# A change to a kernel

A Trainium2 kernel in raw Bass. Each change is traced through the code before it is run; then its result is given, and at the end why.

## The inputs

From the reference program:

~~~python
D_MODEL = 1024
BATCH = 1
SEQ = 256
DEPTH = 2
N_A_LAYERS = DEPTH // 2
N_B_LAYERS = DEPTH - N_A_LAYERS
EPS = 1e-6
NEG_INF = -1e30
GDN_QK_HEADS = 8
GDN_V_HEADS = 16
GDN_HEAD_DIM = 128
GDN_QK_DIM = GDN_QK_HEADS * GDN_HEAD_DIM
GDN_V_DIM = GDN_V_HEADS * GDN_HEAD_DIM
GDN_CONV_DIM = 2 * GDN_QK_DIM + GDN_V_DIM
GDN_IN_DIM = GDN_CONV_DIM + GDN_V_DIM + 2 * GDN_V_HEADS
GDN_CONV_WIDTH = 4
GDN_CHUNK = 64
SWA_Q_HEADS = 16
SWA_KV_HEADS = 4
SWA_GROUP = SWA_Q_HEADS // SWA_KV_HEADS
SWA_HEAD_DIM = 64
SWA_WINDOW = 128
SWA_BLOCK = 128
REL_BUCKETS = 32
REL_MAX_DISTANCE = 128
D_FF = 2816
FFN_CONV_WIDTH = 3
DEPTH_2 = 1
CHUNK = 64
Q_BLOCK = 128
GLA_HEADS = 4
GLA_DK = 128
GLA_DV = 256
GLA_LOWRANK = 16
GLA_GATE_TEMP = 16.0
MLA_HEADS = 8
MLA_Q_LORA = 384
MLA_KV_LORA = 256
MLA_NOPE = 128
MLA_ROPE = 64
MLA_V = 128
ROPE_THETA = 10000.0
D_FF_2 = ((8 * D_MODEL // 3 + 255) // 256) * 256
NORM_EPS = 1e-6
D_IN = sum(IN_SPLITS)
GLA_WIDTH = GLA_HEADS * GLA_DV
def setup_inputs(seed=0):
    out = dict(first_inputs(seed))
    for name, value in second_inputs(seed + 1).items():
        if name != "x":
            out[name + "_2"] = value
    return out
def setup_inputs(seed=0):
    import zlib
    import numpy as np
    out = dict(_drawn_inputs(seed))
    spreads = {}
    factors = {'kv_norm_w': 6.245,
     'b_norm_w': 8.0,
     'b_sinks': 15.092,
     'gla_norm_2': 27.816,
     'q_norm_2': 8.0,
     'kv_norm_2': 8.0,
     'b_gate_2': 8.0,
     'post_mix_norm_2': 3.307,
     'pre_ffn_norm_2': 3.408,
     'post_ffn_norm_2': 49.477,
     'b_a2_2': 3.87}
    for name, (base, spread) in spreads.items():
        noise = np.random.default_rng([zlib.crc32(name.encode()), seed]).standard_normal(out[name].shape)
        drawn = base * np.exp(spread * noise) if base else spread * noise
        out[name] = jnp.asarray(drawn.astype(out[name].dtype))
    for name, factor in factors.items():
        out[name] = (out[name] * factor).astype(out[name].dtype)
    return out
~~~

## The kernel

This version passes the check below. Parts that the changes do not touch are left out, as marked.

~~~python
from contextlib import ExitStack
import numpy as np
import concourse.bass as bass
from concourse import mybir
F32 = mybir.dt.float32
F32R = mybir.dt.float32r
I32 = mybir.dt.int32
ALU = mybir.AluOpType
ACT = mybir.ActivationFunctionType
AX = mybir.AxisListType
P = 128
SEQ, NT = 256, 2
D, KD = 1024, 8
UNIT = 1024
RING = 6
EPS = 1e-6
BIG = 1e30
VH = 16
QKH = 8
HD = 128
FF, NF = 2816, 22
AH, AHD = 16, 64
LEVELS = 7
GH, GDV = 4, 256
MH = 8
QL, KVL = 384, 256
BANDX = 383
PLAN = [("ba", 1), ("qkv", 32), ("z", 16), ("wout", 16), ("ffn0", 3 * NF), ("kv", 4), ("wq", 8), ("wo", 8),
# ... lines 29 to 35 left out
UNITS = _n
COLS = [("a_norm", 8), ("ffn0_norm", 8), ("kv_norm", 8), ("b_norm", 8), ("ffn1_norm", 8),
# ... lines 38 to 44 left out
NCOLS = _n
TABS = [("ident", 128), ("buckets", 384), ("ones", 128), ("tri", 128), ("future", 128), ("levels", LEVELS * 64),
# ... lines 47 to 51 left out
NTABS = _n
class Named(dict):
    def __getattr__(self, name):
        return self[name]
def unit(k, i=0):
    return Named(u=k + RING * i, q=k // RING + i, s=k % RING,
                           first=isinstance(i, int) and k + RING * i < RING)
def build(nc, x, stream, cols, tabs, rows, w_a2, rel_table, positions, out, band_scratch):
    with ExitStack() as ctx:
        def sb(name, shape, dt=F32):
            return ctx.enter_context(nc.sbuf_tensor(name, shape, dt))
        def sem(name):
            return ctx.enter_context(nc.semaphore(name))
        def sems(stage, names):
            return Named(**{n: sem(f"{stage}_{n}") for n in names.split()})
# ... lines 67 to 81 left out
        AREA = 19100
# ... lines 83 to 92 left out
        ps = [ctx.enter_context(nc.psum_tensor(f"bank{b}", [P, 512], F32)) for b in range(8)]
        def tabv(name):
            n = dict(TABS)[name]
            return tab[:, TAB[name]:TAB[name] + n]
        def colv(name, i=0, step=1):
            c = COL[name] + i
            return col[:, c:c + 1] if isinstance(c, int) else col[:, bass.ds(c, 1)]
# ... lines 100 to 102 left out
        def load_unit(sp, n):
            if not n.first:
                sp.wait_ge(lo_ready, n.u - RING + 1)
            src = stream[n.u] if isinstance(n.u, int) else stream[bass.ds(n.u, 1)].rearrange("a p c -> p (a c)")
            sp.dma_start(raw[:, n.s, :], src).then_inc(landed[n.s], 16)
        def round_unit(act, n):
            act.wait_ge(landed[n.s], 16 * n.q + 16)
            if not n.first:
                act.wait_ge(unit_done, n.u - RING + 1)
            act.activation(whi[:, n.s, :], raw[:, n.s, :], ACT.Copy).then_inc(hi_ready, 1)
        def rest_of_unit(pool, n):
            pool.wait_ge(hi_ready, n.u + 1)
            pool.tensor_tensor(wlo[:, n.s, :], raw[:, n.s, :], whi[:, n.s, :].bitcast(F32),
                               ALU.subtract).then_inc(lo_ready, 1)
        def refill(act, n):
            k = n if isinstance(n, Named) else unit(n)
            if isinstance(k.u, int) and k.u + RING >= UNITS:
                return
            round_unit(act, Named(u=k.u + RING, q=k.q + 1, s=k.s, first=False))
        def three(out_ap, a_hi, a_lo, b_hi, b_lo, start, stop):
            nc.tensor.matmul(out_ap, a_hi, b_hi, start=start, stop=False)
            nc.tensor.matmul(out_ap, a_hi, b_lo, start=False, stop=False)
            return nc.tensor.matmul(out_ap, a_lo, b_hi, start=False, stop=stop)
# ... lines 126 to 137 left out
        def tokens_still(pe, n, banks, slots, width, ah, al, first, last, halves_first=False):
            pe.wait_ge(lo_ready, n.u + 1)
            halves = len(banks[0])
            order = [(t, h) for t in range(NT) for h in range(halves)]
            if halves_first:
                order = [(t, h) for h in range(halves) for t in range(NT)]
            for t, h in order:
                tok = slice(t * P, t * P + P)
                for i, k in enumerate(slots):
                    w0 = (i * halves + h) * width
                    w = slice(w0, w0 + width)
                    mm = three(banks[t][h], ah[:, k, tok], al[:, k, tok], whi[:, n.s, w],
                               wlo[:, n.s, w], first and i == 0, last and i == len(slots) - 1)
            mm.then_inc(unit_done, 1)
        def chain(eng, name):
            s, n = sem(name), [0]
            def link(ins):
                n[0] += 1
                ins.then_inc(s, 1)
                eng.wait_ge(s, n[0])
            return link
# ... lines 159 to 161 left out
        def inverse_root(dve, y, w, n, eps, tmp):
            dve_link(dve.tensor_scalar(w, w, 1.0 / n, eps, ALU.mult, ALU.add))
            dve_link(dve.tensor_scalar(y.bitcast(I32), w.bitcast(I32), -0.5, float(0x5F3759DF), ALU.mult, ALU.add))
            for _ in range(3):
                dve_link(dve.tensor_tensor(tmp, y, w, ALU.mult))
                dve_link(dve.scalar_tensor_tensor(tmp, tmp, -0.5, y, ALU.mult, ALU.mult))
                dve_link(dve.scalar_tensor_tensor(y, tmp, 1.5, y, ALU.add, ALU.mult))
        def inverse_root_of_one(dve, y, w, n, eps, tmp):
            dve_link(dve.tensor_scalar(w, w, -0.5 / n, -0.5 * eps, ALU.mult, ALU.add))
            dve_link(dve.tensor_scalar(y.bitcast(I32), w.bitcast(I32), -0.5,
                                       float(0x5F3759DF - 0x400000 - 0x40000000), ALU.mult, ALU.add))
            for _ in range(3):
                dve_link(dve.scalar_tensor_tensor(tmp, w, y, y, ALU.mult, ALU.mult))
                dve_link(dve.scalar_tensor_tensor(y, tmp, 1.5, y, ALU.add, ALU.mult))
        TURNS = {"a": [("a_norm", 0)], "ffn0": [("ffn0_norm", 0)], "b": [("kv_norm", 0), ("b_norm", 8)],
                 "attn": [(None, 0)], "ffn1": [("ffn1_norm", 0)], "mix": [("pre_mix", 0)],
                 "gla": [("gla_norm", 0)], "mla": [(None, 8)], "mixed": [(None, 0)],
                 "ffn2": [("pre_ffn", 0)]}
        TR = sems("turn", "ready turned hi lo")
        TB, _i, _c = {}, 0, 0
        for _k, _v in TURNS.items():
            _c += 8 * len(_v)
            TB[_k] = Named(ready=4 * _i, halves_first=_k in ("attn", "gla", "mla", "mixed"), turned=4 * _i, split=_c - 8 * len(_v), done=_c)
            _i += 1
        def weight_of(name, k):
            return 1.0 if name is None else colv(name, k % 2 if name == "gla_norm" else k)
        def keep_clock(pe, bank, n):
            for _ in range(n // 4):
                pe.matmul(bank[:], ident, tab[:, 0:512], start=True, stop=True)
            for _ in range(n % 4):
                pe.matmul(bank[:, 0:P], ident, ident, start=True, stop=True)
        def turn_pe(pe, key, src, before=0, between=0, after=0):
            b = TB[key]
            keep_clock(pe, ps[7], before)
            order = [(t, pair) for t in range(NT) for pair in range(4)]
            if b.halves_first:
                order = [(t, pair) for pair in range(4) for t in range(NT)]
            for i, (t, pair) in enumerate(order):
                half = pair // 2
                if i == 4:
                    keep_clock(pe, ps[3], between)
                if pair % 2 == 0:
                    pe.wait_ge(TR.ready, b.ready + 1 + (2 * half + t if b.halves_first else 2 * t + half))
                for k in (2 * pair, 2 * pair + 1):
                    c = k % 2 * SEQ + t * P
                    mm = pe.transpose(ps[4 + pair][:, c:c + P], src[:, t, k * P:k * P + P], ident)
                if t == NT - 1:
                    mm.then_inc(TR.turned, 1)
            keep_clock(pe, ps[3], after)
        def split_of(key, copy=0):
            n = len(TURNS[key])
            return lambda k: TB[key].split + 2 * n * (k // 2) + 2 * copy + k % 2 + 1
        def turn_act(act, key):
            for pair in range(4):
                act.wait_ge(TR.turned, TB[key].turned + pair + 1)
                for name, slot in TURNS[key]:
                    for k in (2 * pair, 2 * pair + 1):
                        act.activation(xhi[:, slot + k, :], ps[4 + pair][:, k % 2 * SEQ:k % 2 * SEQ + SEQ],
                                       ACT.Copy, scale=weight_of(name, k)).then_inc(TR.hi, 1)
# ... lines 221 to 230 left out
        NORMS = {k: i for i, k in enumerate(["a", "ffn0", "b", "ffn1", "final", "mix", "post_mix",
                                             "ffn2", "post_ffn"])}
        squares, rescaled = sem("squares"), sem("rescaled")
        HALVES = [(t, h, slice(h * 512, h * 512 + 512)) for t in range(NT) for h in range(2)]
        def norm_act(act, key, ready, value, src=None):
            for i, (t, h, cols) in enumerate(HALVES):
                st = 8 * NORMS[key] + i
                act.wait_ge(ready, value(t, h))
                act.activation(scr[:, t, cols], src[t][h] if src else resid[:, t, cols], ACT.Square,
                               accum_out=stat[:, st:st + 1]).then_inc(squares, 1)
# ... lines 241 to 258 left out
        FS = {f: sems(f"ffn{f}", "first tap conv silu act hi lo resid") for f in range(3)}
# ... lines 260 to 262 left out
        ACC = [[ps[0][:], ps[1][:]], [ps[2][:], ps[3][:]]]
        def ffn_unit(f, j, i, what):
            b = BASE[f"ffn{f}"]
            if what == "down":
                return unit(b + 3 * j + 4 if j < NF - 1 else b + 3 * NF - 1, i)
            half = 0 if what == "gate" else 1
            return unit(b + half if j == 0 else b + 3 * j - 1 + half, i)
# ... lines 270 to 272 left out
            def up(j, i, reused):
                for half, what in enumerate(("gate", "val")):
                    if reused:
                        pe.wait_ge(bank_free, per_tile * (j - 2) + 2 * per_tile * i + (half + 1 if conv else 1))
                    weights_still(pe, ffn_unit(f, j, i, what), [ps[4 + j % 2 * 2 + half][:, 0:SEQ]], KD, 0,
                                  None if reused or j or half else split_of(f"ffn{f}"))
            def down(j, i, first=False, last=False):
                pe.wait_ge(s.lo, j + 2 * i + 1)
                p = j % 2
                tokens_still(pe, ffn_unit(f, j, i, "down"), ACC, [0], 512, fhi[:, p:p + 1, :],
                             flo[:, p:p + 1, :], first, last)
# ... lines 284 to 361 left out
        def add_residual(dve, last_unit, done):
            dve.wait_ge(unit_done, last_unit + 1)
            for t in range(NT):
                for h in range(2):
                    r = resid[:, t, h * 512:h * 512 + 512]
                    dve.tensor_tensor(r, r, ACC[t][h], ALU.add).then_inc(done, 1)
        CV = sems("qkv", "first tap conv silu square turned copied_v copied_k")
        GT = sems("gate", "copied ba exp absx logs g beta cum cum_copied")
# ... lines 370 to 389 left out
        Z = carve(_groups, 2, NT * 512)[0]
        gsc = sb("gsc", [P, 18 * 32])
        def gs(i, heads=16):
            return gsc[:, i * 32:i * 32 + 32].rearrange("p (t h) -> p t h", t=NT)
        BETA, G, GC, EGC, NEGC, DEC, RK, NK, BRK, RK2B, RKDEC, ROQ, SSQ, TMP, TMP2, OSS, ORS, NGC = range(18)
        def gates_copy(act):
            act.wait_ge(unit_done, BASE["ba"] + 1)
            act.activation(cba[0:32, :], ps[0][0:32, 0:SEQ], ACT.Copy).then_inc(GT.copied, 1)
            refill(act, BASE["ba"])
# ... lines 399 to 489 left out
            def copy_v(b):
                dve.wait_ge(CV.turned, b + 1)
                dve.tensor_copy(V[:, :, (b - 16) * P:(b - 15) * P],
                                ps[4 + b % 3][:, 0:SEQ].rearrange("p (t c) -> p t c", t=NT)).then_inc(CV.copied_v, 1)
# ... lines 494 to 518 left out
        DN = sems("delta", "setup decay mat init prod masked tpm updated flipped tt r1 vn1p vn1 o1p s1p s1 kqs r2 "
                  "vn2p vn2 o2p o squares normed cleared gated z_silu turned hi lo resid exps")
        XB_, YB_ = ((ps[0], ps[2]), (ps[4], ps[6])), ((ps[1], ps[3]), (ps[5], ps[7]))
        BOTH = [(m, t) for m in range(2) for t in range(NT)]
        def by_head(i, t, g):
            c = i * 32 + t * 16 + 4 * g
            return gsc[:, c:c + 4].unsqueeze(2).broadcast_to([P, 4, P])
        def scalar(i, t, h):
            c = i * 32 + t * 16 + h
            return gsc[:, c:c + 1]
        def heads(bank, n=P):
            return bank[:, 0:4 * n].rearrange("p (h c) -> p h c", h=4)
        def blocks(flat, s, half):
            return flat.rearrange("p (n two s) -> p n two s", two=2, s=s)[:, :, half, :]
        def flat(buf):
            return buf.rearrange("p h c -> p (h c)")
        def group_cols(x, t, g):
            return x[:, t, g * 512:g * 512 + 512].rearrange("p (h c) -> p h c", h=4)
        def slot_of(k):
            return (k + 8) % 16
        def delta_pe(pe):
            pe.wait_ge(CV.copied_v, 16)
            def flip(p, lv, i):
                m, t = BOTH[i]
                for h in range(4):
                    mm = pe.transpose(YB_[m][t][:, h * P:h * P + P], bufs[m][t].T[:, h, :], ident)
                mm.then_inc(DN.flipped, 1)
# ... lines 546 to 691 left out
            def refill_pair(pair):
                for k in (2 * pair, 2 * pair + 1):
                    refill(act, BASE["wout"] + k)
# ... lines 695 to 728 left out
            def pairs(i):
                return gs(i).rearrange("p t (h r) -> p t h r", r=2)
            def shared(i, q=0):
                return gs(i)[:, :, 8 * q:8 * q + 8].unsqueeze(3).broadcast_to([P, NT, 8, 2])
# ... lines 733 to 766 left out
                        else:
                            product = flat(b.Pm)
                            dve.wait_ge(DN.masked, p * LEVELS * 4 + i + 1)
                        left = blocks(flat(b.T), s, 0)
                        dve.tensor_tensor(left, left, blocks(product, s, 0), ALU.subtract).then_inc(DN.updated, 1)
                    if 1 <= lv <= 4:
                        m, t = BOTH[lv - 1]
                        v = group_cols(V, t, 2 * p + m)
                        dve.tensor_tensor(v, v, by_head(TMP, t, 2 * p + m), ALU.mult).then_inc(DN.r1, 1)
                for m, (b0, b1) in enumerate(bufs):
                    g = 2 * p + m
                    dve.wait_ge(DN.vn1p, g + 1)
                    dve_link(dve.tensor_tensor(b0.Pm, heads(XB_[m][0]), by_head(BRK, 0, g), ALU.mult))
                    dve.tensor_tensor(b0.T, b0.Pm, by_head(RKDEC, 0, g), ALU.mult).then_inc(DN.vn1, 1)
                for m, (b0, b1) in enumerate(bufs):
                    g = 2 * p + m
                    dve.wait_ge(DN.kqs, g + 1)
                    dve_link(dve.tensor_tensor(b1.Pm, heads(XB_[m][1]), by_head(NEGC, 1, g), ALU.mult))
                    dve.wait_ge(DN.r1, 4 * p + 4)
                    dve.tensor_tensor(b1.M, group_cols(V, 1, g), b1.Pm, ALU.add).then_inc(DN.r2, 1)
                    dve.wait_ge(DN.r2, g + 1)
                    dve_link(dve.tensor_tensor(b1.Pm, heads(YB_[m][1]), by_head(EGC, 1, g), ALU.mult))
                for m in range(2):
                    g = 2 * p + m
                    dve.wait_ge(DN.o1p, g + 1)
                    dve.tensor_tensor(group_cols(V, 0, g), heads(XB_[m][0]), by_head(ROQ, 0, g),
                                      ALU.mult).then_inc(DN.o, 1)
                for m, (b0, b1) in enumerate(bufs):
                    g = 2 * p + m
                    dve.wait_ge(DN.vn2p, g + 1)
                    dve.tensor_tensor(b0.T, heads(YB_[m][0]), by_head(BRK, 1, g), ALU.mult).then_inc(DN.vn2, 1)
                for m, (b0, b1) in enumerate(bufs):
                    g = 2 * p + m
                    dve.wait_ge(DN.o2p, g + 1)
                    dve_link(dve.tensor_tensor(b1.Pm, heads(XB_[m][1]), b1.Pm, ALU.add))
                    dve.tensor_tensor(group_cols(V, 1, g), b1.Pm, by_head(ROQ, 1, g), ALU.mult).then_inc(DN.o, 1)
            dve.wait_ge(DN.squares, 32)
            inverse_root(dve, gsc[:, ORS * 32:ORS * 32 + 32], gsc[:, OSS * 32:OSS * 32 + 32], HD, EPS, root_tmp[:])
            for c in range(4):
                for t in range(NT):
                    v = group_cols(V, t, c)
                    dve.tensor_tensor(v, v, by_head(ORS, t, c), ALU.mult).then_inc(DN.normed, 1)
            def split(pair):
                dve.wait_ge(DN.hi, pair + 1)
                s = slot_of(2 * pair)
                dve.scalar_tensor_tensor(xlo[:, s:s + 2, :].rearrange("p a b -> p (a b)"),
                                         ps[4 + pair % 4][:], colv("out_norm"),
                                         xhi[:, s:s + 2, :].rearrange("p a b -> p (a b)").bitcast(F32),
                                         ALU.mult, ALU.subtract).then_inc(DN.lo, 1)
            for c in range(4):
                for t in range(NT):
                    dve.wait_ge(DN.z_silu, 2 * c + t + 1)
                    dve.wait_ge(DN.normed, 2 * c + t + 1)
                    v = group_cols(V, t, c)
                    dve.tensor_tensor(v, v, Z[:, c % 2, t * 512:t * 512 + 512].rearrange("p (h c) -> p h c", h=4),
                                      ALU.mult).then_inc(DN.gated, 1)
                if c in (1, 2):
                    split(2 * c - 2)
                    split(2 * c - 1)
            for pair in range(4, 8):
                split(pair)
            add_residual(dve, BASE["wout"] + 15, DN.resid)
        AT = sems("attn", "scores maxed exps turned copied outs sunk total inverse")
        bias_, _o = carve(0, AH, SEQ)
        QT, _o = carve(_o, 8, SEQ)
        KT, _o = carve(_o, 2, SEQ)
        VN = carve(_o, NT, 4 * P)[0].rearrange("p t (g c) -> p t g c", g=4)
        _o += NT * 4 * P
        swa = Named(heads=AH, width=AHD, share=2, base=0, AO=carve(8192, NT, D)[0])
        swa["S"], _o = carve(12288, 3, 384)
        swa["PT"], _o = carve(_o, 2, 384)
        row_b_a2, _o = carve(15872, 512)
        row_final, _o = carve(_o, D)
        PARTS = (slice(0, P), slice(P, 384))
        att_stat = sb("att_stat", [P, 4 * 32])
        def att(i, n):
            return att_stat[:, i * 32:i * 32 + 2 * n].rearrange("p (h t) -> p h t", t=NT)
        def attention_pe(pe, a, scores, v):
            n, b = a.heads, a.base
            for j in range(n + 2):
                if j < n:
                    if j >= 2:
                        pe.wait_ge(AT.maxed, b + j - 1)
                    scores(j, ps[4 + j % 2]).then_inc(AT.scores, 1)
                h = j - 1
                if 0 <= h < n:
                    pe.wait_ge(AT.exps, b + h + 1)
                    if h >= 2:
                        pe.wait_ge(AT.copied, b + h - 1)
                    for c in range(3):
                        mm = pe.transpose(ps[6 + h % 2][:, c * P:c * P + P], a.S[:, h % 3, c * P:c * P + P], ident)
                    mm.then_inc(AT.turned, 1)
                h = j - 2
                if h >= 0:
                    pe.wait_ge(AT.copied, b + h + 1)
                    pt, c = a.PT[:, h % 2, :], h // a.share * P
                    o = [ACC[t][c // 512][:, c % 512:c % 512 + P] for t in range(NT)]
                    first, last = h % a.share == 0, h % a.share == a.share - 1
                    pe.matmul(o[0], pt[:, 0:P], v(h, 0), start=first, stop=last)
                    pe.matmul(o[1], pt[:, P:SEQ], v(h, 0), start=first, stop=False)
                    pe.matmul(o[1], pt[:, SEQ:384], v(h, 1), start=False, stop=last).then_inc(AT.outs, 1)
        def attention_act(act, a, extra):
            n, b = a.heads, a.base
            for j in range(n + 1):
                if j < n:
                    act.wait_ge(AT.maxed, b + j + 1)
                    for t in range(NT):
                        ins = act.activation(a.S[:, j % 3, PARTS[t]], a.S[:, j % 3, PARTS[t]], ACT.Exp,
                                             bias=att(0, n)[:, j, t:t + 1], accum_out=att(1, n)[:, j, t:t + 1])
                    ins.then_inc(AT.exps, 1)
                h = j - 1
                if h >= 0:
                    act.wait_ge(AT.turned, b + h + 1)
                    if h >= 2:
                        act.wait_ge(AT.outs, b + h - 1)
                    act.activation(a.PT[:, h % 2, :], ps[6 + h % 2][:, 0:384], ACT.Copy).then_inc(AT.copied, 1)
                if j == n // 2 + 1:
                    extra(0)
            extra(1)
        def attention_dve(dve, a, bias, least, extra):
            n, b = a.heads, a.base
            for j in range(n):
                dve.wait_ge(AT.scores, b + j + 1)
                if j >= 3:
                    dve.wait_ge(AT.turned, b + j - 2)
                for t in range(NT):
                    ins = dve.tensor_tensor_reduce(a.S[:, j % 3, PARTS[t]], ps[4 + j % 2][:, PARTS[t]], bias(j, t),
                                                   1.0, least(j), ALU.add, ALU.max,
                                                   accum_out=att(2, n)[:, j, t:t + 1])
                dve_link(ins)
                dve.tensor_scalar(att(0, n)[:, j, :], att(2, n)[:, j, :], -1.0, None, ALU.mult).then_inc(AT.maxed, 1)
                if j == n // 2 + 2:
                    attention_finish(dve, a, extra, 0)
            attention_finish(dve, a, extra, 1)
        def attention_finish(dve, a, extra, half):
            n, b, hs = a.heads, a.base, a.heads // 2
            own = slice(half * hs, half * hs + hs)
            dve.wait_ge(AT.exps, b + hs * (half + 1))
            extra(half)
            dve_link(dve.reciprocal(att(3, n)[:, own, :], att(1, n)[:, own, :]))
            dve.wait_ge(AT.outs, b + hs * (half + 1))
            for t in range(NT):
                dve.tensor_tensor(
                    a.AO[:, t, half * 512:half * 512 + 512].rearrange("p (h c) -> p h c", h=hs),
                    ACC[t][half].rearrange("p (h c) -> p h c", h=hs),
                    att(3, n)[:, own, t:t + 1].broadcast_to([P, hs, a.width]), ALU.mult).then_inc(TR.ready, 1)
        SW = sems("swa", "bias row_final row_b cleared copied resid")
        def swa_load(act):
            act.wait_ge(IN.band_out, 16)
            skewed = bass.AP(tensor=band_scratch.tensor, offset=band_scratch.offset + P - 1,
                             ap=[[BANDX, P], [P * 384, AH], [1, SEQ]])
            act.dma_start(bias_, skewed).then_inc(SW.bias, 16)
            act.dma_start(posi, positions.broadcast_to([P, SEQ])).then_inc(IN.pos, 16)
            act.dma_start(row_final, rows["final"].broadcast_to([P, D])).then_inc(SW.row_final, 16)
            act.dma_start(row_b_a2, rows["b_a2"].broadcast_to([P, 512])).then_inc(SW.row_b, 16)
        def swa_pe(pe):
            for b in range(2):
                weights_still(pe, unit(BASE["kv"] + b), [ps[b][:, 0:SEQ]], KD, 0, None if b else split_of("b"))
            for k in range(2):
                tokens_still(pe, unit(BASE["kv"] + 2 + k), [[ps[4][:, 0:SEQ]], [ps[5][:, 0:SEQ]]],
                             [4 * k + i for i in range(4)], SEQ, xhi, xlo, k == 0, k == 1)
            pe.wait_ge(TR.lo, TB["b"].done)
            for b in range(8):
                if b >= 2:
                    pe.wait_ge(SW.copied, b + 1 if b >= 4 else b - 1)
                weights_still(pe, unit(BASE["wq"] + b), [ps[(2 + b) % 4][:, 0:SEQ]], KD, 8)
            def scores(j, bank):
                half = slice(j % 2 * AHD, j % 2 * AHD + AHD)
                q, k = QT[half, j // 2, :], KT[half, j // 8, :]
                pe.matmul(bank[:, 0:P], q[:, 0:P], k[:, 0:P], start=True, stop=True)
                return pe.matmul(bank[:, P:384], q[:, P:SEQ], k, start=True, stop=True)
            def v(j, t):
                return VN[:, t, j // 8 * 2 + j % 2, :]
            pe.wait_ge(SW.copied, 12)
            attention_pe(pe, swa, scores, v)
            turn_pe(pe, "attn", swa.AO)
            for k in range(KD):
                pe.wait_ge(TR.lo, split_of("attn")(k))
                tokens_still(pe, unit(BASE["wo"] + k), ACC, [k], 512, xhi, xlo, k == 0, k == KD - 1)
        def swa_act(act):
            def copy(last, dst, bank, scale=1.0):
                act.wait_ge(unit_done, last + 1)
                act.activation(dst, ps[bank][:, 0:SEQ], ACT.Copy, scale=scale).then_inc(SW.copied, 1)
            for b in range(2):
                copy(BASE["kv"] + b, KT[:, b, :], b)
                refill(act, BASE["kv"] + b)
            refill(act, BASE["kv"] + 2)
            for t in range(NT):
                act.wait_ge(unit_done, BASE["kv"] + 4)
                act.wait_ge(SW.cleared, 1)
                for half in range(2):
                    ins = act.activation(
                        VN[:, t].rearrange("p (g two) c -> p g two c", two=2)[:, :, half, half * AHD:half * AHD + AHD],
                        ps[4 + t][:, 0:SEQ].rearrange("p (g two c) -> p g two c", g=2, two=2)[:, :, half, :], ACT.Copy)
                ins.then_inc(SW.copied, 1)
            refill(act, BASE["kv"] + 3)
            for b in range(8):
                copy(BASE["wq"] + b, QT[:, b, :], (2 + b) % 4, AHD ** -0.5)
                refill(act, BASE["wq"] + b)
            def sink_exps(half):
                own = att(2, AH)[:, half * 8:half * 8 + 8, :]
                act.wait_ge(AT.sunk, half + 1)
                act.activation(own, own, ACT.Exp).then_inc(AT.total, 1)
            attention_act(act, swa, sink_exps)
            turn_act(act, "attn")
            for k in range(KD):
                refill(act, BASE["wo"] + k)
        def swa_clear(dve):
            dve.memset(VN, 0.0).then_inc(SW.cleared, 1)
        def swa_dve(dve):
            sinks = small[:, 32:48]
            dve.wait_ge(SW.bias, 16)
            def sink_terms(half):
                own = slice(half * 8, half * 8 + 8)
                dve.tensor_tensor(att(2, AH)[:, own, :], att(0, AH)[:, own, :],
                                  sinks[:, own].unsqueeze(2).broadcast_to([P, 8, NT]), ALU.add).then_inc(AT.sunk, 1)
                dve.wait_ge(AT.total, half + 1)
                sums = att(1, AH)[:, own, :]
                dve_link(dve.tensor_tensor(sums, sums, att(2, AH)[:, own, :], ALU.add))
            attention_dve(dve, swa, lambda j, t: bias_[:, j, (P, 0)[t]:SEQ], lambda j: sinks[:, j:j + 1], sink_terms)
            turn_dve(dve, "attn")
            add_residual(dve, BASE["wo"] + KD - 1, SW.resid)
        MX = sems("mix", "w_a2 row_gate row_post row_ffn copied la_made la_x la_ln la suffix decays kdec "
                  "c_squares c_ready c_turned c_hi c_lo gates_in sigmoid kv state o o_squares up_copied "
                  "rope_made roped ya_used")
        GV, _o = carve(0, NT, D)
        GK, _o = carve(_o, NT, 512)
        GQT, _o = carve(_o, GH, SEQ)
        LA, _s1 = carve(_o, NT, 512)
        ST, _o = carve(_o, 2, GH * GDV)
        GG, _o = carve(_o, NT, D)
        GA, _o = carve(_o, NT, D)
        GB, _o = carve(_o, NT, D)
        OG, _t = carve(_o, NT, D)
        LT, _t = carve(_o, NT, 512)
        LX, _t = carve(_t, NT, 512)
        CQ, _o = carve(_t, NT, QL)
        CKV, _o = carve(_o, NT, KVL)
        XB, _o = carve(_o, SEQ)
        QN, _t = carve(0, MH, SEQ)
        KN, _t = carve(_t, MH, SEQ)
        VM, _t = carve(_t, NT, D)
        row_post, _t = carve(14336, D)
        row_ffn, _t = carve(_t, D)
        QP, _t = carve(16384, 4, SEQ)
        W_A2, _t = carve(17408, 512)
        KP, _t = carve(17920, SEQ)
        mla = Named(heads=MH, width=P, share=1, base=AH, S=swa.S, PT=swa.PT, AO=carve(6144, NT, D)[0])
        DC = att_stat[:, 0:16]
        OSQ, CSQ = att_stat[:, 32:48], att_stat[:, 64:72]
        CHUNKS = ("gk0", "gv0", "gv1", "gg0", "gg1", "gates0", "gates1", "gates2", "gates3")
        def block2_pe(pe):
            turn_pe(pe, "mix", scr, 50, 4, 4)
            for k in range(4):
                pe.wait_ge(TR.lo, split_of("mix")(2 * k + 1))
                tokens_still(pe, unit(BASE["cq"] + k), [[ps[t][:, 0:QL]] for t in range(NT)], [2 * k, 2 * k + 1],
                             QL, xhi, xlo, k == 0, k == 3)
            for k in range(2):
                tokens_still(pe, unit(BASE["ckv"] + k), [[ps[2 + t][:, 0:KVL]] for t in range(NT)],
                             [4 * k + i for i in range(4)], KVL, xhi, xlo, k == 0, k == 1)
            weights_still(pe, unit(BASE["x"]), [ps[4][:, 0:SEQ]], KD, 0)
            for h in range(GH):
                if h == 3:
                    pe.wait_ge(MX.copied, 5)
                weights_still(pe, unit(BASE["gq"] + h), [ps[(5, 6, 7, 4)[h]][:, 0:SEQ]], KD, 0)
            pe.wait_ge(MX.w_a2, 16)
            pe.wait_ge(MX.copied, 7)
            for t in range(NT):
                mm = pe.matmul(ps[5 + t][:], XB[0:16, t * P:t * P + P], W_A2[0:16, :], start=True, stop=True)
            mm.then_inc(MX.la_made, 1)
            for c, name in enumerate(CHUNKS):
                pair = c % 2 * 2
                if c <= 6:
                    pe.wait_ge(MX.copied, (2, 4, 11, 13, 15, 17, 19)[c])
                else:
                    pe.wait_ge(MX.gates_in, 2 * (c - 6))
                for k in range(4):
                    tokens_still(pe, unit(BASE[name[:-1]] + int(name[-1]) * 4 + k), [[ps[pair][:]], [ps[pair + 1][:]]],
                                 [2 * k, 2 * k + 1], 512, xhi, xlo, k == 0, k == 3)
                if c == 0:
                    pe.wait_ge(MX.la, 1)
                    pe.wait_ge(MX.copied, 8)
                    for t in range(NT):
                        pe.matmul(ps[5 + t][:], tabv("later"), LA[:, t, :], start=True, stop=True)
                        for h in range(GH):
                            i = (t * GH + h) * 2
                            mm = pe.matmul(ps[7][:, i:i + 2], LA[:, t, h * P:h * P + P],
                                           col[:, COL["chunk_of"]:COL["chunk_of"] + 2], start=True, stop=True)
                    mm.then_inc(MX.suffix, 1)
                if c == 3:
                    pe.wait_ge(MX.c_ready, 1)
                    pe.wait_ge(MX.decays, 2)
                    pe.wait_ge(MX.copied, 9)
                    for bank, src, ks in ((4, CQ, (0, 1)), (5, CQ, (2,)), (6, CKV, (0, 1))):
                        for i, k in enumerate(ks):
                            for t in range(NT):
                                mm = pe.transpose(ps[bank][:, i * SEQ + t * P:i * SEQ + t * P + P],
                                                  src[:, t, k * P:k * P + P], ident)
                        mm.then_inc(MX.c_turned, 1)
            pe.wait_ge(MX.c_lo, 5)
            pe.wait_ge(MX.kdec, 1)
            pe.wait_ge(MX.gates_in, 8)
            for c in range(2 * NT + 1):
                if c < 2 * NT:
                    t, half = c // 2, slice(c % 2 * 64, c % 2 * 64 + 64)
                    if c >= 2:
                        pe.wait_ge(MX.state, c - 1)
                    for h in range(GH):
                        mm = pe.matmul(ps[4 + c % 2 * 2 + h // 2][:, h % 2 * GDV:h % 2 * GDV + GDV],
                                       GK[half, t, h * P:h * P + P], GV[half, t, h * GDV:h * GDV + GDV],
                                       start=True, stop=True)
                    mm.then_inc(MX.kv, 1)
                c -= 1
                if c >= 0:
                    t, half = c // 2, slice(c % 2 * 64, c % 2 * 64 + 64)
                    pe.wait_ge(MX.state, c + 1)
                    for h in range(GH):
                        mm = pe.matmul(ACC[t][h // 2][half, h % 2 * GDV:h % 2 * GDV + GDV],
                                       GQT[:, h, c * 64:c * 64 + 64], ST[:, c % 2, h * GDV:h * GDV + GDV],
                                       start=True, stop=True)
                    mm.then_inc(MX.o, 1)
            for i in range(6):
                if i >= 4:
                    pe.wait_ge(MX.up_copied, i - 3)
                b = ps[4 + i % 4]
                weights_still(pe, unit(BASE["uq"] + i), [b[:, 0:SEQ], b[:, SEQ:512]], 3, 8)
            for i in range(2):
                pe.wait_ge(MX.up_copied, 4 + 2 * i)
                banks = (ps[6], ps[7]) if i == 0 else (ps[4], ps[5])
                weights_still(pe, unit(BASE["kn"] + i), [b[:, c:c + SEQ] for b in banks for c in (0, SEQ)], 2, 11)
            pe.wait_ge(TR.ready, TB["gla"].ready + 4)
            for i in range(2):
                tokens_still(pe, unit(BASE["vm"] + i), ACC, [11 + i], 512, xhi, xlo, i == 0, i == 1)
            pe.wait_ge(MX.up_copied, 10)
            turn_pe(pe, "gla", OG)
            pe.wait_ge(MX.up_copied, 14)
            for k in range(KD):
                pe.wait_ge(TR.lo, split_of("gla")(k))
                tokens_still(pe, unit(BASE["ogla"] + k), ACC, [k], 512, xhi, xlo, k == 0, k == KD - 1)
                if k == 2:
                    pe.wait_ge(TR.lo, TB["gla"].done)
                    for i in range(2):
                        pe.matmul(ps[4 + i][:], tabv("swap"), QP[:, 2 * i:2 * i + 2, :], start=True, stop=True)
                    pe.matmul(ps[6][:, 0:SEQ], tabv("dup")[64:P, :], XB[64:P, :], start=True, stop=True)
                    pe.matmul(ps[6][:, SEQ:512], tabv("dup_swap")[64:P, :], XB[64:P, :], start=True,
                              stop=True).then_inc(MX.rope_made, 1)
            pe.wait_ge(MX.roped, 1)
            def scores(h, bank):
                half = slice(h % 2 * 64, h % 2 * 64 + 64)
                for q, keys, cols in ((slice(0, P), slice(0, P), slice(0, P)),
                                      (slice(P, SEQ), slice(0, SEQ), slice(P, 384))):
                    pe.matmul(bank[:, cols], QN[:, h, q], KN[:, h, keys], start=True, stop=False)
                    mm = pe.matmul(bank[:, cols], QP[half, h // 2, q], KP[half, keys], start=False, stop=True)
                return mm
            pe.wait_ge(MX.ya_used, 4)
            attention_pe(pe, mla, scores, lambda h, t: VM[:, t, h * P:h * P + P])
            turn_pe(pe, "mla", mla.AO)
            for k in range(KD):
                pe.wait_ge(TR.lo, split_of("mla")(k))
                tokens_still(pe, unit(BASE["omla"] + k), ACC, [8 + k], 512, xhi, xlo, k == 0, k == KD - 1,
                             halves_first=True)
            turn_pe(pe, "mixed", GA)
            for k in range(KD):
                pe.wait_ge(TR.lo, split_of("mixed")(k))
                tokens_still(pe, unit(BASE["w2"] + k), ACC, [k], 512, xhi, xlo, k == 0, k == KD - 1)
            turn_pe(pe, "ffn2", scr, 50, 4, 4)
            ffn_pe(pe, 2, False)
        def block2_act(act):
            def copy(last, dst, bank, func=ACT.Copy, scale=1.0, done=MX.copied):
                act.wait_ge(unit_done, last + 1)
                act.activation(dst, bank, func, scale=scale).then_inc(done, 1)
            act.wait_ge(FS[1].resid, 1)
            act.dma_start(W_A2[0:16, :], w_a2).then_inc(MX.w_a2, 16)
            norm_act(act, "final", FS[1].resid, lambda t, h: 2 * t + h + 1)
            norm_act(act, "mix", rescaled, lambda t, h: 2 * t + h + 1)
            turn_act(act, "mix")
            act.dma_start(scr[:].rearrange("p t c -> p (t c)"),
                          rows["b_gate"].broadcast_to([P, 2 * D])).then_inc(MX.row_gate, 16)
            for name, n, dst, b0, width in (("cq", 4, CQ, 0, QL), ("ckv", 2, CKV, 2, KVL)):
                for k in range(n - 1):
                    refill(act, BASE[name] + k)
                for t in range(NT):
                    copy(BASE[name] + n - 1, dst[:, t, :], ps[b0 + t][:, 0:width])
                refill(act, BASE[name] + n - 1)
            copy(BASE["x"], XB, ps[4][:, 0:SEQ])
            refill(act, BASE["x"])
            for h in range(GH):
                copy(BASE["gq"] + h, GQT[:, h, :], ps[(5, 6, 7, 4)[h]][:, 0:SEQ], scale=float(P) ** -0.5)
                refill(act, BASE["gq"] + h)
            act.wait_ge(MX.copied, 4)
            for i, (src, width) in enumerate(((CQ, QL), (CKV, KVL))):
                for t in range(NT):
                    act.activation(LX[:, t, 0:width], src[:, t, :], ACT.Square,
                                   accum_out=CSQ[:, 2 * i + t:2 * i + t + 1]).then_inc(MX.c_squares, 1)
                act.wait_ge(MX.c_squares, 2 * i + 2)
            act.wait_ge(MX.la_x, 1)
            act_link(act.activation(LT, LA, ACT.Abs))
            act_link(act.activation(LT, LT, ACT.Exp, scale=-1.0))
            act.activation(LT, LT, ACT.Ln, bias=ones[:, 0:1]).then_inc(MX.la_ln, 1)
            def chunk(c):
                name = CHUNKS[c]
                last = BASE[name[:-1]] + int(name[-1]) * 4 + 3
                for k in range(3, 0, -1):
                    refill(act, last - k)
                half = int(name[-1]) * 512
                dst, func = {"gk": (GK, ACT.Copy), "gv": (GV, ACT.Copy), "gg": (GG, ACT.Silu)}.get(name[:-1], (None, None))
                if dst is not None:
                    for t in range(NT):
                        copy(last, dst[:, t, half:half + 512], ps[c % 2 * 2 + t][:], func)
                refill(act, last)
            chunk(0)
            act.wait_ge(MX.suffix, 1)
            for t in range(NT):
                ins = act.activation(LX[:, t, :], ps[5 + t][:], ACT.Exp, scale=1.0 / 16.0)
            ins.then_inc(MX.decays, 1)
            act.activation(DC, ps[7][:, 0:16], ACT.Exp, scale=1.0 / 16.0).then_inc(MX.decays, 1)
            chunk(1)
            chunk(2)
            chunk(3)
            i = 0
            for n, (bank, name, ks, slot) in enumerate(((4, "q_norm", (0, 1), 8), (5, "q_norm", (2,), 10),
                                                        (6, "kv2_norm", (0, 1), 11))):
                act.wait_ge(MX.c_turned, n + 1)
                for i, k in enumerate(ks):
                    act.activation(xhi[:, slot + i, :], ps[bank][:, i * SEQ:i * SEQ + SEQ], ACT.Copy,
                                   scale=colv(name, k)).then_inc(MX.c_hi, 1)
            for c in range(4, 9):
                chunk(c)
            act.wait_ge(MX.gates_in, 8)
            for g in (GA, GB):
                act.activation(g, g, ACT.Sigmoid).then_inc(MX.sigmoid, 1)
            for h in range(NT * GH):
                if h % GH == 0:
                    act.wait_ge(MX.o, 2 * (h // GH) + 2)
                t, q = h // GH, h % GH
                act.activation(scr[:, t, q * GDV:q * GDV + GDV], ACC[t][q // 2][:, q % 2 * GDV:q % 2 * GDV + GDV],
                               ACT.Square, accum_out=OSQ[:, h:h + 1]).then_inc(MX.o_squares, 1)
            for i in range(6):
                dst = QN[:, 2 * i:2 * i + 2, :] if i < 4 else QP[:, 2 * i - 8:2 * i - 6, :]
                copy(BASE["uq"] + i, dst, ps[4 + i % 4][:].rearrange("p (a b) -> p a b", a=2), scale=192.0 ** -0.5, done=MX.up_copied)
                refill(act, BASE["uq"] + i)
            for i in range(4):
                copy(BASE["kn"] + i // 2, KN[:, 2 * i:2 * i + 2, :],
                     ps[(6, 7, 4, 5)[i]][:].rearrange("p (a b) -> p a b", a=2), done=MX.up_copied)
                if i % 2:
                    refill(act, BASE["kn"] + i // 2)
            refill(act, BASE["vm"])
            for i in range(4):
                copy(BASE["vm"] + 1, VM[:, i // 2, i % 2 * 512:i % 2 * 512 + 512], ACC[i // 2][i % 2], done=MX.up_copied)
            refill(act, BASE["vm"] + 1)
            turn_act(act, "gla")
            for k in range(KD):
                refill(act, BASE["ogla"] + k)
            act.wait_ge(MX.rope_made, 1)
            act.dma_start(row_post, rows["post_mix"].broadcast_to([P, D])).then_inc(MX.row_post, 16)
            act.dma_start(row_ffn, rows["post_ffn"].broadcast_to([P, D])).then_inc(MX.row_ffn, 16)
            attention_act(act, mla, lambda half: None)
            turn_act(act, "mla")
            for k in range(KD):
                refill(act, BASE["omla"] + k)
            turn_act(act, "mixed")
            for k in range(KD):
                refill(act, BASE["w2"] + k)
            norm_act(act, "post_mix", unit_done, lambda t, h: BASE["ffn2"], ACC)
            norm_act(act, "ffn2", rescaled, lambda t, h: 5 + 2 * t + h)
            turn_act(act, "ffn2")
            ffn_act(act, 2, False)
            norm_act(act, "post_ffn", unit_done, lambda t, h: UNITS, ACC)
        def block2_dve(dve):
            dve.wait_ge(SW.row_final, 16)
            norm_dve(dve, "final", row_final)
            norm_dve(dve, "mix")
            turn_dve(dve, "mix")
            dve.wait_ge(MX.la_made, 1)
            dve.wait_ge(SW.row_b, 16)
            for t in range(NT):
                ins = dve.tensor_tensor(LA[:, t, :], ps[5 + t][:], row_b_a2, ALU.add)
            ins.then_inc(MX.la_x, 1)
            dve.wait_ge(MX.la_ln, 1)
            dve.scalar_tensor_tensor(LA, LA, 0.0, LT, ALU.min, ALU.subtract).then_inc(MX.la, 1)
            dve.wait_ge(MX.c_squares, 4)
            for i, (src, width) in enumerate(((CQ, QL), (CKV, KVL))):
                ss, r = CSQ[:, 2 * i:2 * i + 2], CSQ[:, 4 + 2 * i:6 + 2 * i]
                inverse_root(dve, r, ss, width, EPS, root_tmp[:, 0:2])
                for t in range(NT):
                    ins = dve.tensor_scalar(src[:, t, :], src[:, t, :], r[:, t:t + 1], None, ALU.mult)
            ins.then_inc(MX.c_ready, 1)
            dve.wait_ge(MX.decays, 1)
            dve.wait_ge(MX.copied, 11)
            dve.tensor_tensor(GK, GK, LX, ALU.mult).then_inc(MX.kdec, 1)
            n = 0
            for bank, name, ks, slot in ((4, "q_norm", (0, 1), 8), (5, "q_norm", (2,), 10), (6, "kv2_norm", (0, 1), 11)):
                n += len(ks)
                dve.wait_ge(MX.c_hi, n)
                for i, k in enumerate(ks):
                    dve.scalar_tensor_tensor(xlo[:, slot + i, :], ps[bank][:, i * SEQ:i * SEQ + SEQ], colv(name, k),
                                             xhi[:, slot + i, :].bitcast(F32), ALU.mult, ALU.subtract).then_inc(MX.c_lo, 1)
            dve.wait_ge(MX.row_gate, 16)
            for c in range(4):
                dve.wait_ge(unit_done, BASE["gates"] + 4 * c + 4)
                for t in range(NT):
                    dve.tensor_tensor((GA, GB)[c // 2][:, t, c % 2 * 512:c % 2 * 512 + 512],
                                      ps[(c + 1) % 2 * 2 + t][:], scr[:, c // 2, c % 2 * 512:c % 2 * 512 + 512],
                                      ALU.add).then_inc(MX.gates_in, 1)
            dve.wait_ge(MX.decays, 2)
            for c in range(2 * NT):
                dve.wait_ge(MX.kv, c + 1)
                if c >= 2:
                    dve.wait_ge(MX.o, c - 1)
                if c:
                    dve.wait_ge(MX.state, c)
                for h in range(GH):
                    new, old = (ST[:, i % 2, h * GDV:h * GDV + GDV] for i in (c, c + 1))
                    kv = ps[4 + c % 2 * 2 + h // 2][:, h % 2 * GDV:h % 2 * GDV + GDV]
                    i = (c // 2 * GH + h) * 2 + c % 2
                    if c == 0:
                        ins = dve.tensor_copy(new, kv)
                    else:
                        ins = dve.scalar_tensor_tensor(new, old, DC[:, i:i + 1], kv, ALU.mult, ALU.add)
                ins.then_inc(MX.state, 1)
            dve.wait_ge(MX.o_squares, 8)
            inverse_root(dve, OSQ[:, 8:16], OSQ[:, 0:8], GDV, EPS, root_tmp[:, 0:8])
            for half in range(2):
                for t in range(NT):
                    i = 8 + t * GH + half * 2
                    o = OG[:, t, half * 512:half * 512 + 512]
                    dve_link(dve.tensor_tensor(o.rearrange("p (h c) -> p h c", h=2),
                                               ACC[t][half].rearrange("p (h c) -> p h c", h=2),
                                               OSQ[:, i:i + 2].unsqueeze(2).broadcast_to([P, 2, GDV]), ALU.mult))
                    dve.tensor_tensor(o, o, GG[:, t, half * 512:half * 512 + 512], ALU.mult).then_inc(TR.ready, 1)
            turn_dve(dve, "gla")
            dve.wait_ge(MX.rope_made, 1)
            dve.wait_ge(IN.rope, 1)
            dve.wait_ge(IN.sin, 2)
            part = scr[:, 0, :].rearrange("p (a b) -> p a b", a=4)
            kpart = scr[:, 1, 0:SEQ]
            for i in range(2):
# ... lines 1304 to 1312 left out
            for t in range(NT):
                for half in range(2):
                    g = GA[:, t, half * 512:half * 512 + 512]
                    dve.tensor_tensor(g, g, ACC[t][half], ALU.mult).then_inc(MX.ya_used, 1)
            mask = tabv("chunk_mask")
            attention_dve(dve, mla, lambda h, t: mask[:, PARTS[t]], lambda h: -BIG, lambda half: None)
            turn_dve(dve, "mla")
            dve.wait_ge(unit_done, BASE["omla"] + KD)
            dve.wait_ge(MX.ya_used, 4)
            for half in range(2):
                for t in range(NT):
                    a, b = (g[:, t, half * 512:half * 512 + 512] for g in (GA, GB))
                    dve_link(dve.tensor_tensor(b, b, ACC[t][half], ALU.mult))
                    dve.tensor_tensor(a, a, b, ALU.add).then_inc(TR.ready, 1)
            turn_dve(dve, "mixed")
            dve.wait_ge(MX.row_post, 16)
            norm_dve(dve, "post_mix", row_post, ACC)
# ... lines 1330 to 1334 left out
        IN = sems("in", "tabs ident cols small pos rel x0 x1 band_ps band band_out sin scaled rope angle")
# ... lines 1336 to 1340 left out
        def load_x(sp):
            sp.dma_start(resid[:, 0, :], x[0:P, :]).then_inc(IN.x0, 16)
            sp.dma_start(resid[:, 1, :], x[P:SEQ, :]).then_inc(IN.x1, 16)
        def load_parameters(act):
            act.dma_start(tab[:, 0:512], tabs[:, 0:512]).then_inc(IN.ident, 16)
            act.dma_start(col[:], cols).then_inc(IN.cols, 16)
            act.dma_start(rel[0:32, :], rel_table).then_inc(IN.rel, 16)
            act.dma_start(small[:], rows["small"].broadcast_to([P, 48])).then_inc(IN.small, 16)
        def band_out(act):
            act.wait_ge(IN.band, 1)
            act.dma_start(band_scratch, band[0:16, :].unsqueeze(1).broadcast_to([16, P, 384])).then_inc(IN.band_out, 16)
        def rope_act(act):
            for n, dst in enumerate((sinT, cosT)):
                act.wait_ge(IN.angle, n + 1)
                act.activation(dst[:], dst[:], ACT.Sin).then_inc(IN.sin, 1)
        def start_pe(pe):
            pe.wait_ge(IN.ident, 16)
            pe.wait_ge(IN.rel, 16)
            pe.wait_ge(IN.scaled, 1)
            pe.matmul(ps[1][0:16, 0:BANDX], rel[0:33, :], tabv("buckets")[0:33, 0:BANDX], start=True,
                      stop=True).then_inc(IN.band_ps, 1)
        def start_dve(dve):
            dve.memset(rel[32:33, :], -BIG).then_inc(IN.scaled, 1)
            dve_link(dve.memset(band[0:16, :], 0.0))
            dve.wait_ge(IN.band_ps, 1)
            dve.tensor_copy(band[0:16, 0:BANDX], ps[1][0:16, 0:BANDX]).then_inc(IN.band, 1)
            dve.wait_ge(IN.cols, 16)
# ... lines 1368 to 1439 left out
        def _(pe):
            start_pe(pe)
            turn_pe(pe, "a", scr, 0, 4, 4)
            qkv_pe(pe)
            delta_pe(pe)
            turn_pe(pe, "ffn0", scr, 24, 4, 4)
            ffn_pe(pe, 0, True)
            turn_pe(pe, "b", scr, 24, 4, 4)
            swa_pe(pe)
            turn_pe(pe, "ffn1", scr, 24, 4, 4)
            ffn_pe(pe, 1, True)
            block2_pe(pe)
# ... lines 1452 to 1472 left out
def t5_buckets(dist):
    n = np.maximum(dist, 0)
    nf = np.maximum(n, 1).astype(np.float32)
    scale = np.float32(np.log(128 / 16))
    large = 16 + (np.log(nf / np.float32(16)) / scale * np.float32(16)).astype(np.int32)
    return np.where(n < 16, n, np.minimum(large, 31))
# ... lines 1479 to 1497 left out
def still(w, blocks_per_unit=1, pad_to=UNIT):
    kt, nb = w.shape[0] // P, w.shape[1] // P
    u = w.reshape(kt, P, nb // blocks_per_unit, blocks_per_unit, P).transpose(2, 1, 3, 0, 4)
    u = u.reshape(u.shape[0], P, -1)
    return np.pad(u, ((0, 0), (0, 0), (0, pad_to - u.shape[2])))
def moving(w, kts, width):
    kt, nc_ = w.shape[0] // P, w.shape[1] // width
    u = w.reshape(kt // kts, kts, P, nc_, width).transpose(3, 0, 2, 1, 4).reshape(-1, P, kts * width)
    return np.pad(u, ((0, 0), (0, 0), (0, UNIT - u.shape[2])))
def ffn_units(up_gate, up_val, down):
    g, v, d = still(up_gate), still(up_val), moving(down, 1, D)
    order = [g[0], v[0], g[1], v[1], d[0]]
    for j in range(2, NF):
        order += [g[j], v[j], d[j - 1]]
    return np.stack(order + [d[NF - 1]])
# ... lines 1513 to 1545 left out
    def by_partition(v):
        return v.reshape(-1, P).T
# ... lines 1548 to 1572 left out
def kernel(**inputs):
# ... lines 1574 to 1577 left out
    ap = {k: nc.dram_tensor(k, v.shape, mybir.dt.from_np(v.dtype), kind="ExternalInput").ap()
          for k, v in arrays.items()}
    out = nc.dram_tensor("out_0", (SEQ, D), F32, kind="ExternalOutput").ap()
    band_scratch = nc.dram_tensor("band_scratch", (AH, P, 384), F32).ap()
# ... lines 1582 to 1587 left out
~~~

## The check

Each version is built for the chip and then run in the instruction-level simulator with its race detector on. The run must end, and the outputs must be finite and agree with the reference within bounds. A version can fail by a data race, a semaphore race, a deadlock, NaN or inf, wrong values, a read of memory that it has not written, or a refusal by the build. The simulator fills memory that was never written with NaN and refuses most reads of bytes that still belong to an earlier tile.

## Change 1, to the kernel above

~~~diff
--- before.py
+++ after.py
@@ -939,7 +939,7 @@
                 return VN[:, t, j // 8 * 2 + j % 2, :]
             pe.wait_ge(SW.copied, 12)
             attention_pe(pe, swa, scores, v)
-            turn_pe(pe, "attn", swa.AO)
+            turn_pe(pe, "attn", swa.AO, 4)
             for k in range(KD):
                 pe.wait_ge(TR.lo, split_of("attn")(k))
                 tokens_still(pe, unit(BASE["wo"] + k), ACC, [k], 512, xhi, xlo, k == 0, k == KD - 1)
@@ -1120,12 +1120,12 @@
                 return mm
             pe.wait_ge(MX.ya_used, 4)
             attention_pe(pe, mla, scores, lambda h, t: VM[:, t, h * P:h * P + P])
-            turn_pe(pe, "mla", mla.AO)
+            turn_pe(pe, "mla", mla.AO, 4)
             for k in range(KD):
                 pe.wait_ge(TR.lo, split_of("mla")(k))
                 tokens_still(pe, unit(BASE["omla"] + k), ACC, [8 + k], 512, xhi, xlo, k == 0, k == KD - 1,
                              halves_first=True)
-            turn_pe(pe, "mixed", GA)
+            turn_pe(pe, "mixed", GA, 10, 0, 4)
             for k in range(KD):
                 pe.wait_ge(TR.lo, split_of("mixed")(k))
                 tokens_still(pe, unit(BASE["w2"] + k), ACC, [k], 512, xhi, xlo, k == 0, k == KD - 1)
~~~

### Trace

1. Hunks in order.
 - `swa_pe`: the "attn" `turn_pe` gets `before=4`. This adds matmuls into `ps[7]` from `ident` and `tab[:, 0:512]`.
 - `block2_pe`, "mla": `before=4`, the same bank and operands.
 - `block2_pe`, "mixed": `before=10, between=0, after=4`. This adds writes to `ps[7]` before the transposes and to `ps[3]` after them.
 - No semaphore, shape of a tile or allocation changes.

2. Size of the added work. `keep_clock(pe, bank, n)` issues `n // 4` full matmuls and `n % 4` narrow ones. For 4 that is one write of `bank[:]`, 512 fp32 = 2048 bytes, one bank. For 10 it is two full writes and two of `bank[:, 0:P]`. For 0 both ranges are empty. Each has `start=True, stop=True` and no `then_inc`, so no count on `unit_done`, `TR.turned` or `AT.outs` moves.

3. Are the operands written? `TABS` begins with `ident` 128 and `buckets` 384, so columns 0 to 511 are filled by `act.dma_start(tab[:, 0:512], ...)`, and `start_pe` waits `IN.ident` at 16 on this same queue. Could the table be gone late in the kernel? `turn_pe(pe, "ffn2", scr, 50, 4, 4)` reads the same columns after all three sites, so they are needed intact until then. Both operands are SBUF and the output is PSUM, legal for TensorE.

4. Hunk 1: does ScalarE still read `ps[7]`? `attention_pe` transposes head h into `ps[6 + h % 2]`: h=0 goes to `ps[6]`, h=1 to `ps[7]`, h=8 to `ps[6]`, h=15 to `ps[7]`. Its reader is `act.activation(a.PT[:, h % 2, :], ps[6 + h % 2][:, 0:384], ACT.Copy).then_inc(AT.copied, 1)`. At j=17, h=15, PE executes `pe.wait_ge(AT.copied, b + h + 1)`, which is 16 with b=0. The sixteenth increment belongs to that last copy, so the read has completed before the added write.

5. Other readers of bank 7 there: VectorE takes scores from `ps[4 + j % 2]`, banks 4 and 5, and `attention_finish` reads `ACC`, banks 0 to 3. Neither meets bank 7. The finish may be running while the dummy matmul executes, but in other banks.

6. Hunk 2 repeats this with n=8, b=16. Head 0 is in `ps[6]`, head 7 in `ps[7]`; the last wait is `AT.copied >= 24`, met by 16 earlier copies plus 8. Closed by that wait.

7. Hunk 3, `ps[7]`: the "mla" turn put pair 3 in `ps[4 + 3]`, read by ScalarE for hi and by VectorE for lo. In the omla loop at k=7, `split_of("mla")(7)` gives split + 2*3 + 1 + 1 = split + 8, equal to that turn's `done`. The body of `turn_dve` is left out; its `TR.lo` increments are the ones this count names, and their low part needs `xhi` from the hi copy. The existing wait therefore covers all eight slots, before any omla unit of k=7 and the dummies behind it.

8. Hunk 3, `ps[3]` afterwards: this bank is `ACC[1][1]`, holding the omla result. Has VectorE consumed it? The loop is half outer, t inner: `dve_link(dve.tensor_tensor(b, b, ACC[t][half], ALU.mult))`, then the add increments `TR.ready`. Increments 1 to 4 are (0,0), (0,1), (1,0), (1,1) as (half, t). "mixed" is halves-first, so PE waits `b.ready + 1 + 2 * half + t`: at pair 0 for 1 and 2, at pair 2 for 3 and 4. The multiply reading bank 3 finishes before increment 4, because `dve_link` waits on it. `keep_clock(pe, ps[3], after)` stands after the whole loop, so it follows the wait for 4.

9. What would `between` have done? It fires at i=4, before the (1,1) wait, when bank 3 may be unread. The hunk passes 0, so nothing is written there.

10. Do the dummies leave values or written-bits that matter? In `ps[7]` the following transposes rewrite columns 0 to 511 (two slots by two tokens of 128) before `TR.turned` lets readers in. The Trainium skill's PSUM page says matmuls complete in program order and that a first matmul clears bits over its bank. In `ps[3]` the w2 group starts with `first and i == 0` at k=0, so identity products are overwritten. `norm_act` for "post_mix" reads `ACC` only at `unit_done >= BASE["ffn2"]`.

11. ScalarE and VectorE reading the "mixed" transposes use banks 4 to 7, while the trailing dummy uses bank 3: no collision. No wait is added, so no cycle can form.

12. Forecast: no fault found. The riskiest access is the write to `ps[3]` after "mixed"; it is closed by the `TR.ready` wait at `b.ready + 4`. The version should pass.

Verdict before the run: it passes the check (chance of passing: 95 in 100).

### Result

The version passed the check.

## Why change 1 passed

A near version failed with a data race:

~~~text
PsumBankConflict: PSUM bank conflict (core 0): DVE READ(bank3) and the earlier PE WRITE(bank3) both use PSUM bank 3, partitions 0-31, and nothing orders them: the earlier instruction is PE instruction #3914 and engine DVE is only synchronized with PE instructions through #3903.
Prior Instruction I-5568 :  PE Matmult out=[dt.float32@bank3_set:[[512, 128], [1, 128]]] in=[dt.float32@tab_set:[[2240, 128], [1, 128]], dt.float32@tab_set:[[2240, 128], [1, 128]]] start_tensor_calc=True stop_tensor_calc=True tile_size=(128, 128) tile_position=(0, 0) 
[cut]
~~~

From that version to this one:

~~~diff
--- before.py
+++ after.py
@@ -940,5 +940,5 @@
             pe.wait_ge(SW.copied, 12)
             attention_pe(pe, swa, scores, v)
-            turn_pe(pe, "attn", swa.AO, 4, 2, 0)
+            turn_pe(pe, "attn", swa.AO, 4)
             for k in range(KD):
                 pe.wait_ge(TR.lo, split_of("attn")(k))
@@ -1121,10 +1121,10 @@
             pe.wait_ge(MX.ya_used, 4)
             attention_pe(pe, mla, scores, lambda h, t: VM[:, t, h * P:h * P + P])
-            turn_pe(pe, "mla", mla.AO, 4, 2, 0)
+            turn_pe(pe, "mla", mla.AO, 4)
             for k in range(KD):
                 pe.wait_ge(TR.lo, split_of("mla")(k))
                 tokens_still(pe, unit(BASE["omla"] + k), ACC, [8 + k], 512, xhi, xlo, k == 0, k == KD - 1,
                              halves_first=True)
-            turn_pe(pe, "mixed", GA, 10, 4, 4)
+            turn_pe(pe, "mixed", GA, 10, 0, 4)
             for k in range(KD):
                 pe.wait_ge(TR.lo, split_of("mixed")(k))
~~~

The place most easily broken is `ps[3]`, which is `ACC[1][1]`. In `attention_finish` VectorE reads `ACC[t][half]` and raises `TR.ready` once per read, half 0 first. `turn_pe` runs "attn" and "mla" pair by pair, and `if i == 4: keep_clock(pe, ps[3], between)` stands before the wait for half 1. There TensorE has waited only for the two half-0 increments. In this version `between` is 0 at all three changed sites, so nothing is written at that point.

The near version passed `between=2` at "attn" and "mla", two matmuls of 128 columns; the message shows that width in bank 3 with `tab_set` for both operands. VectorE is synchronized through #3903, likely the last increment of `AT.outs`. One dummy, eight transposes and two dummies after it end at #3914, if only those are counted. The message does not say which of the two sites it is. "mixed" with `between=4` would write 512 columns, so it is not the reported write, but it had the same gap.

The rule is in the message: one bank, two engines, nothing orders them. The PSUM page states it for the chip. The trailing writes after "mixed" follow the wait for `b.ready + 4`, and the leading `ps[7]` writes follow `AT.copied` or the `TR.lo` wait.

The trace in hindsight. The forecast was right. Steps 8 and 9 decided it: step 8 places the trailing `ps[3]` write behind the fourth `TR.ready` increment, and step 9 says that a write at i=4 would come while bank 3 may be unread, which is what the near version's run reports. Recounted: `AT.copied` reaches 16 and then 24, `split_of("mla")(7)` is split + 8, and 10 gives two wide and two narrow matmuls. Steps 7 and 11 rest partly on `turn_dve`, whose body is left out, and step 8 on `dve_link`, whose definition is not printed. The pass settles those doubts for the simulator only.

To carry over. When filler matmuls are added around a transpose that waits half by half, compare each filler's bank with the reads whose completion has been awaited at that exact point; in the halves-first order a filler in the middle precedes the wait for the second half.
